# Order of the background modulation jobs, and bank reseeding between the input-projection segments

A Trainium2 kernel in Tile, reviewed for correctness before it was run.

## The reference

~~~python
import math
import jax, jax.numpy as jnp
from jax import lax
import numpy as np
D_MODEL = 2048
BATCH = 1
SEQ = 256
DEPTH = 1
SSM_WIDTH = D_MODEL // 2
SSM_GROUP = 16
SSM_GROUPS = SSM_WIDTH // SSM_GROUP
SSM_STATE = 64
DT_MIN = 0.001
DT_MAX = 0.1
ATTN_HEADS = 8
HEAD_DIM = 128
ATTN_WIDTH = ATTN_HEADS * HEAD_DIM
MOBA_BLOCK = 256
MOBA_TOPK = 3
Q_BLOCK = 128
REL_BUCKETS = 32
REL_MAX_DIST = 128
D_FF = 4 * D_MODEL
N_MOD = 6
EPS = 1e-6
NEG_INF = -1e30
IN_WIDTH = SSM_WIDTH + 3 * ATTN_WIDTH + 2 * D_MODEL
kernel_name = "hybrid_s5_moba_gated_block"
def rms_norm(x, g):
    x32 = x.astype(jnp.float32)
    y = x32 * lax.rsqrt(jnp.mean(x32 * x32, axis=-1, keepdims=True) + EPS)
    return (y * g.astype(jnp.float32)).astype(x.dtype)
def _ssm_combine(lhs, rhs):
    a_re1, a_im1, b_re1, b_im1 = lhs
    a_re2, a_im2, b_re2, b_im2 = rhs
    a_re = a_re2 * a_re1 - a_im2 * a_im1
    a_im = a_re2 * a_im1 + a_im2 * a_re1
    b_re = a_re2 * b_re1 - a_im2 * b_im1 + b_re2
    b_im = a_re2 * b_im1 + a_im2 * b_re1 + b_im2
    return (a_re, a_im, b_re, b_im)
def s5_branch(u, a_re, a_im, log_dt, b_re, b_im, c_re, c_im, d_skip, w_glu, b_glu):
    bsz, seq_len, _ = u.shape
    f32 = jnp.float32
    u32 = u.astype(f32).reshape(bsz, seq_len, SSM_GROUPS, SSM_GROUP)
    a_re = a_re.astype(f32)
    a_im = a_im.astype(f32)
    dt = jnp.exp(log_dt.astype(f32))[:, None]
    mag = jnp.exp(dt * a_re)
    abar_re = mag * jnp.cos(dt * a_im)
    abar_im = mag * jnp.sin(dt * a_im)
    den = a_re * a_re + a_im * a_im
    p_re = abar_re - 1.0
    f_re = (p_re * a_re + abar_im * a_im) / den
    f_im = (abar_im * a_re - p_re * a_im) / den
    b_re = b_re.astype(f32)
    b_im = b_im.astype(f32)
    bbar_re = f_re[..., None] * b_re - f_im[..., None] * b_im
    bbar_im = f_re[..., None] * b_im + f_im[..., None] * b_re
    bu_re = jnp.einsum('blgp,gnp->blgn', u32, bbar_re)
    bu_im = jnp.einsum('blgp,gnp->blgn', u32, bbar_im)
    a_seq_re = jnp.broadcast_to(abar_re, bu_re.shape)
    a_seq_im = jnp.broadcast_to(abar_im, bu_im.shape)
    _, _, s_re, s_im = lax.associative_scan(
        _ssm_combine, (a_seq_re, a_seq_im, bu_re, bu_im), axis=1)
    y = (jnp.einsum('blgn,gpn->blgp', s_re, c_re.astype(f32))
         - jnp.einsum('blgn,gpn->blgp', s_im, c_im.astype(f32)))
    y = y.reshape(bsz, seq_len, SSM_WIDTH) + d_skip.astype(f32) * u32.reshape(bsz, seq_len, SSM_WIDTH)
    y = jax.nn.gelu(y).astype(u.dtype)
    return y * jax.nn.sigmoid(y @ w_glu + b_glu)
def t5_bucket(rel):
    n = jnp.maximum(rel, 0)
    max_exact = REL_BUCKETS // 2
    nf = jnp.maximum(n, 1).astype(jnp.float32)
    large = max_exact + (jnp.log(nf / max_exact) / math.log(REL_MAX_DIST / max_exact)
                         * (REL_BUCKETS - max_exact)).astype(jnp.int32)
    large = jnp.minimum(large, REL_BUCKETS - 1)
    return jnp.where(n < max_exact, n, large)
def moba_attention(q, k, v, rel_bias):
    bsz, seq_len = q.shape[0], q.shape[1]
    n_blk = -(-seq_len // MOBA_BLOCK)
    pad = n_blk * MOBA_BLOCK - seq_len
    n_sel = min(MOBA_TOPK, n_blk - 1)
    q = q.transpose(0, 2, 1, 3)
    k = jnp.pad(k.transpose(0, 2, 1, 3), ((0, 0), (0, 0), (0, pad), (0, 0)))
    v = jnp.pad(v.transpose(0, 2, 1, 3), ((0, 0), (0, 0), (0, pad), (0, 0)))
    kb = k.reshape(bsz, ATTN_HEADS, n_blk, MOBA_BLOCK, HEAD_DIM)
    vb = v.reshape(bsz, ATTN_HEADS, n_blk, MOBA_BLOCK, HEAD_DIM)
    kmean = jnp.mean(kb.astype(jnp.float32), axis=3).astype(k.dtype)
    bias_table = rel_bias.T
    head_ix = jnp.arange(ATTN_HEADS)
    n_qblk = seq_len // Q_BLOCK
    scale = HEAD_DIM ** -0.5
    blk_off = jnp.arange(MOBA_BLOCK)
    def one_block(i):
        b = i // n_qblk
        q0 = (i % n_qblk) * Q_BLOCK
        own = q0 // MOBA_BLOCK
        qc = lax.dynamic_slice_in_dim(lax.dynamic_index_in_dim(q, b, 0, keepdims=False),
                                      q0, Q_BLOCK, axis=1)
        kb_b = lax.dynamic_index_in_dim(kb, b, 0, keepdims=False)
        vb_b = lax.dynamic_index_in_dim(vb, b, 0, keepdims=False)
        q_pos = q0 + jnp.arange(Q_BLOCK)
        k_own = lax.dynamic_index_in_dim(kb_b, own, 1, keepdims=False)
        v_own = lax.dynamic_index_in_dim(vb_b, own, 1, keepdims=False)
        rel_own = q_pos[:, None] - (own * MOBA_BLOCK + blk_off)[None, :]
        s_own = (jnp.einsum('hqd,hsd->hqs', qc, k_own).astype(jnp.float32) * scale
                 + bias_table[:, t5_bucket(rel_own)].astype(jnp.float32))
        s_own = jnp.where(rel_own[None] >= 0, s_own, NEG_INF)
        if n_sel == 0:
            p = jax.nn.softmax(s_own, axis=-1).astype(v.dtype)
            return jnp.einsum('hqs,hsd->hqd', p, v_own)
        gate = jnp.einsum('hqd,hnd->hqn', qc, kmean[b]).astype(jnp.float32)
        gate = jnp.where(jnp.arange(n_blk) < own, gate, NEG_INF)
        _, sel = lax.top_k(gate, n_sel)
        valid = jnp.arange(n_sel) < own
        kg = kb_b[head_ix[:, None, None], sel]
        vg = vb_b[head_ix[:, None, None], sel]
        rel_sel = q_pos[None, :, None, None] - (sel[..., None] * MOBA_BLOCK + blk_off)
        s_sel = (jnp.einsum('hqd,hqksd->hqks', qc, kg).astype(jnp.float32) * scale
                 + bias_table[head_ix[:, None, None, None], t5_bucket(rel_sel)].astype(jnp.float32))
        s_sel = jnp.where(valid[None, None, :, None], s_sel, NEG_INF)
        s = jnp.concatenate([s_sel.reshape(ATTN_HEADS, Q_BLOCK, n_sel * MOBA_BLOCK), s_own], axis=-1)
        p = jax.nn.softmax(s, axis=-1).astype(v.dtype)
        p_sel = p[..., :n_sel * MOBA_BLOCK].reshape(ATTN_HEADS, Q_BLOCK, n_sel, MOBA_BLOCK)
        return (jnp.einsum('hqks,hqksd->hqd', p_sel, vg)
                + jnp.einsum('hqs,hsd->hqd', p[..., n_sel * MOBA_BLOCK:], v_own))
    o = lax.map(one_block, jnp.arange(bsz * n_qblk))
    o = o.reshape(bsz, n_qblk, ATTN_HEADS, Q_BLOCK, HEAD_DIM).transpose(0, 1, 3, 2, 4)
    return o.reshape(bsz, seq_len, ATTN_WIDTH)
def setup_inputs(seed: int = 0) -> dict:
    key = jax.random.key(seed)
    ks = jax.random.split(key, 24)
    f32 = jnp.float32
    nrm = lambda k, shape, s: jax.random.normal(k, shape, f32) * s
    n_idx = jnp.arange(SSM_STATE, dtype=f32)
    a_re = -0.5 + nrm(ks[4], (DEPTH, SSM_GROUPS, SSM_STATE), 0.01)
    a_im = math.pi * n_idx + nrm(ks[5], (DEPTH, SSM_GROUPS, SSM_STATE), 0.01)
    log_dt = jax.random.uniform(ks[6], (DEPTH, SSM_GROUPS), f32,
                                math.log(DT_MIN), math.log(DT_MAX))
    return {
        "x": nrm(ks[0], (BATCH, SEQ, D_MODEL), 1.0),
        "c": nrm(ks[1], (BATCH, D_MODEL), 1.0),
        "rel_bias": nrm(ks[2], (REL_BUCKETS, ATTN_HEADS), 0.5),
        "w_ada": nrm(ks[3], (DEPTH, D_MODEL, N_MOD * D_MODEL), 0.5 * D_MODEL ** -0.5),
        "b_ada": nrm(ks[7], (DEPTH, N_MOD * D_MODEL), 0.02),
        "norm_mix_g": 1.0 + nrm(ks[8], (DEPTH, D_MODEL), 0.02),
        "w_in": nrm(ks[9], (DEPTH, D_MODEL, IN_WIDTH), D_MODEL ** -0.5),
        "ssm_a_re": a_re,
        "ssm_a_im": a_im,
        "ssm_log_dt": log_dt,
        "ssm_b_re": nrm(ks[10], (DEPTH, SSM_GROUPS, SSM_STATE, SSM_GROUP), (2 * SSM_GROUP) ** -0.5),
        "ssm_b_im": nrm(ks[11], (DEPTH, SSM_GROUPS, SSM_STATE, SSM_GROUP), (2 * SSM_GROUP) ** -0.5),
        "ssm_c_re": nrm(ks[12], (DEPTH, SSM_GROUPS, SSM_GROUP, SSM_STATE), (2 * SSM_STATE) ** -0.5),
        "ssm_c_im": nrm(ks[13], (DEPTH, SSM_GROUPS, SSM_GROUP, SSM_STATE), (2 * SSM_STATE) ** -0.5),
        "ssm_d": nrm(ks[14], (DEPTH, SSM_WIDTH), 1.0),
        "w_glu": nrm(ks[15], (DEPTH, SSM_WIDTH, SSM_WIDTH), SSM_WIDTH ** -0.5),
        "b_glu": nrm(ks[16], (DEPTH, SSM_WIDTH), 0.02),
        "w_proj_ssm": nrm(ks[17], (DEPTH, SSM_WIDTH, D_MODEL), SSM_WIDTH ** -0.5),
        "w_proj_attn": nrm(ks[18], (DEPTH, ATTN_WIDTH, D_MODEL), ATTN_WIDTH ** -0.5),
        "w_out": nrm(ks[19], (DEPTH, D_MODEL, D_MODEL), D_MODEL ** -0.5),
        "norm_mlp_g": 1.0 + nrm(ks[20], (DEPTH, D_MODEL), 0.02),
        "w_ff1": nrm(ks[21], (DEPTH, D_MODEL, D_FF), D_MODEL ** -0.5),
        "w_ff2": nrm(ks[22], (DEPTH, D_FF, D_MODEL), D_FF ** -0.5),
        "norm_final_g": 1.0 + nrm(ks[23], (D_MODEL,), 0.02),
    }
def reference(x, c, rel_bias, w_ada, b_ada, norm_mix_g, w_in, ssm_a_re, ssm_a_im, ssm_log_dt,
              ssm_b_re, ssm_b_im, ssm_c_re, ssm_c_im, ssm_d, w_glu, b_glu, w_proj_ssm,
              w_proj_attn, w_out, norm_mlp_g, w_ff1, w_ff2, norm_final_g):
    bsz, seq_len, _ = x.shape
    split_at = [SSM_WIDTH, SSM_WIDTH + ATTN_WIDTH, SSM_WIDTH + 2 * ATTN_WIDTH,
                SSM_WIDTH + 3 * ATTN_WIDTH, SSM_WIDTH + 3 * ATTN_WIDTH + D_MODEL]
    c_act = jax.nn.silu(c)
    for l in range(DEPTH):
        mod = c_act @ w_ada[l] + b_ada[l]
        sh1, sc1, g1, sh2, sc2, g2 = [m[:, None, :] for m in jnp.split(mod, N_MOD, axis=-1)]
        h = rms_norm(x, norm_mix_g[l]) * (1.0 + sc1) + sh1
        proj = h @ w_in[l]
        u, q, k, v, ga, gb = jnp.split(proj, split_at, axis=-1)
        y_ssm = s5_branch(u, ssm_a_re[l], ssm_a_im[l], ssm_log_dt[l], ssm_b_re[l], ssm_b_im[l],
                          ssm_c_re[l], ssm_c_im[l], ssm_d[l], w_glu[l], b_glu[l])
        shp = (bsz, seq_len, ATTN_HEADS, HEAD_DIM)
        y_att = moba_attention(q.reshape(shp), k.reshape(shp), v.reshape(shp), rel_bias)
        merged = (jax.nn.sigmoid(ga) * (y_ssm @ w_proj_ssm[l])
                  + jax.nn.sigmoid(gb) * (y_att @ w_proj_attn[l]))
        x = x + g1 * (merged @ w_out[l])
        h2 = rms_norm(x, norm_mlp_g[l]) * (1.0 + sc2) + sh2
        x = x + g2 * (jnp.square(jax.nn.relu(h2 @ w_ff1[l])) @ w_ff2[l])
    return rms_norm(x, norm_final_g)
_drawn_inputs = setup_inputs
def setup_inputs(seed=0):
    import zlib
    import numpy as np
    out = dict(_drawn_inputs(seed))
    spreads = {}
    factors = {'rel_bias': 3.412,
     'norm_mix_g': 8.0,
     'ssm_a_re': 64.0,
     'ssm_a_im': 64.0,
     'ssm_log_dt': 64.0,
     'ssm_b_re': 64.0,
     'ssm_b_im': 64.0,
     'ssm_c_re': 64.0,
     'ssm_c_im': 64.0,
     'w_glu': 2.732,
     'b_glu': 64.0,
     'norm_mlp_g': 6.184,
     'norm_final_g': 8.323}
    for name, (base, spread) in spreads.items():
        noise = np.random.default_rng([zlib.crc32(name.encode()), seed]).standard_normal(out[name].shape)
        drawn = base * np.exp(spread * noise) if base else spread * noise
        out[name] = __import__('jax').numpy.asarray(drawn.astype(out[name].dtype))
    for name, factor in factors.items():
        out[name] = (out[name] * factor).astype(out[name].dtype)
    return out
~~~

## The kernel before

This version passed the check below.

Parts that the change does not touch are left out, as marked.

~~~python
import math
from itertools import chain as chain_
from contextlib import ExitStack, nullcontext
import numpy as np
import concourse.bacc as bacc
import concourse.bass as bass
import concourse.tile as tile
from concourse import mybir
from concourse.bass_utils import run_bass_kernel_spmd as _run
from concourse.masks import make_identity
F32 = mybir.dt.float32
F32R = mybir.dt.float32r
I32 = mybir.dt.int32
AF = mybir.ActivationFunctionType
OP = mybir.AluOpType
AX = mybir.AxisListType
P = 128
S = 256
D = 2048
KT = D // P
DFF = 8192
H = 8
EPS = 1e-6
NEG = -1e30
MAGIC = 12582912.0
# ... lines 26 to 33 left out
GELU_A = math.sqrt(0.044715)
GELU_B = math.sqrt(2.0 / math.pi)
VL = 383
OFF = 300
HOT = 4000
# ... lines 39 to 41 left out
SC = 0.0
NS = 2
SL = 3
# ... lines 45 to 49 left out
RSA = 1.0
RS1 = .12
RS2 = .6
SEGS = ((2, 0, 2), (3, 0, 4), (4, 0, 4), (0, 2, 6), (1, 2, 6), (2, 2, 8), (3, 4, 8), (4, 4, 10), (0, 6, 10),
        (1, 6, 12), (2, 8, 12), (3, 8, 14), (4, 10, 16), (3, 14, 16), (0, 10, 16), (1, 12, 16), (2, 12, 16))
XP = ((0, 4), (4, 8), (8, 12), (12, 14), (14, 16))
RAT = 1.5
RSS = .43
RPA = .55
RWO = .62
RM = .55
NP = 4
NB = 10
VTT = 126
TW = 9
def _bucket_onehot():
    d = np.arange(256)
    nf = np.maximum(d, 1).astype(np.float32)
    large = 16 + (np.log(nf / np.float32(16)) / np.float32(math.log(8.0)) * np.float32(16)).astype(np.int32)
    b = np.where(d < 16, d, np.minimum(large, 31))
    oh = np.zeros((32, VL), np.float32)
    oh[b, 255 - d] = 1.0
    return oh
class Kern:
    def __init__(self, ctx, tc, a, out):
        self.tc, self.nc, self.a, self.out = tc, tc.nc, a, out
        e = ctx.enter_context
        self.cp = e(tc.tile_pool(name="cp", bufs=1))
        self.big = e(tc.tile_pool(name="big", bufs=1))
        self.wp = e(tc.tile_pool(name="wp", bufs=3))
        self.ps = e(tc.tile_pool(name="ps", bufs=1, space=bass.MemoryType.PSUM))
        self.dr = e(tc.tile_pool(name="dr", bufs=1, space=bass.MemoryType.DRAM))
        self.lanes = {}
        self.early = True
        self.sown = self.seed = None
        self.pool8 = None
        self.last = self.gate = self.hgate = self.agate = None
        self.gates = []
        self.done = []
        self.ring = [None] * 7
        self.tiles = 0
    def hot(self):
        return self.tc.high_priority(offset=HOT)
    def bank(self, name):
        return self.ps.tile([P, 512], F32, name=name, tag="mm", bufs=5)
    def four(self, name):
        if self.pool8 is None:
            return [self.bank(f"{name}{b}") for b in range(4)]
        self.pool8 = not self.pool8
        n = 1 if self.pool8 else 4
        return [(self.bank if b >= 4 - n else self.aux)(f"{name}{b}") for b in range(4)]
    def aux(self, name):
        return self.ps.tile([P, 512], F32, name=name, tag="ax", bufs=3)
    def tmp(self, name):
        return self.bank(name) if self.early else self.aux(name)
    def slot(self, tag, shape, dt=F32, name=None):
        return self.big.tile(shape, dt, name=name or tag, tag=tag, bufs=1)
    def a2(self, name):
        self.ahl = self.slot("AHL", [P, KT, 2, S], F32R, name=name)
        self.ah, self.al = self.ahl[:, :, 0, :], self.ahl[:, :, 1, :]
    def after(self, ins=None):
        return self.tc.issue_after(ins.ins) if ins else nullcontext()
    def pin(self, ins):
        return self.tc.keep_in_program_order(ins)
    def lane(self, name, jobs, rate, credit=0.0):
        self.lanes[name] = [list(jobs), rate, credit]
    def step(self):
        for ln in list(self.lanes.values()):
            ln[2] = min(ln[2] + ln[1], 3.0)
            while ln[0] and ln[2] >= 1.0:
                ln[2] -= 1.0
                ln[0].pop(0)()
    def flush(self, *names):
        for n in names or list(self.lanes):
            while self.lanes[n][0]:
                self.lanes[n][0].pop(0)()
    def raw(self):
        while True:
            e = self.ring.pop(0)
            if e is None:
                self.ring.append(e)
                return self.wp.tile([P, 1024], F32, name="wraw", tag="wraw", bufs=7)
            if self.tiles < e[1]:
                self.ring.append(e)
                return e[0]
    def lend(self, home, until):
        self.ring.append((home, until))
    def lend_x(self, kt, until):
        self.lend(self.x[:, kt:kt + 4, :].rearrange("p k s -> p (k s)"), until)
    def load(self, src, kt, c0):
        w = self.raw()
        self.tiles += 1
        with self.after(self.last if self.early else None):
            self.last = self.fetch = self.nc.sync.dma_start(w, src[kt * P:(kt + 1) * P, c0:c0 + 1024])
        return w
    def split(self, hi, lo, src):
        with self.after(self.hgate):
            h = self.nc.scalar.copy(hi, src)
        with self.after(self.gate):
            s = self.nc.vector.tensor_sub(lo, src, hi.bitcast(F32))
        self.done.append((s, h))
        return s
    def stream(self, src, kts, c0, homes=None):
# ... lines 153 to 156 left out
        for n, (kt, c) in enumerate(tiles):
            with self.tc.high_priority(offset=OFF):
# ... lines 159 to 161 left out
                else:
                    hi = self.wp.tile([P, 1024], F32R, name="whi", tag="whi", bufs=4)
                    lo = self.wp.tile([P, 1024], F32R, name="wlo", tag="wlo", bufs=4)
                self.gate, self.hgate = self.gates.pop(0) if self.gates else (None, None)
                self.split(hi, lo, w)
                self.gate = self.hgate = None
# ... lines 168 to 178 left out
    def tile_t(self, banks, hi, lo, xh, xl, first, last, turn=None, blks=range(8)):
        nc = self.nc
        for blk in blks:
# ... lines 182 to 186 left out
            self.mm = nc.tensor.matmul(o, lo[:, c], xh, start=False, stop=last, skip_group_check=True)
    def gemm_t(self, src, kts, c0, xh, xl, koff=0, mid=None, seeds=None, pre=None, units=None):
        banks = self.seeded("pt", seeds)
        n = len(kts)
        for i, (kt, hi, lo) in enumerate(units or self.stream(src, kts, c0)):
            turn = pre(kt) if pre else None
            if mid and i == n // 2:
                mid()
            self.tile_t(banks, hi, lo, xh[:, kt - koff, :], xl[:, kt - koff, :], not seeds and i == 0, i == n - 1, turn)
        return banks
    def gemm_2(self, src, kts, c0s, xh, xl, pre):
        banks = [[self.bank(f"pt{b}") for b in range(4)], [self.aux(f"pu{b}") for b in range(3)]]
        for i, (kt, hi, lo) in enumerate(self.stream(src, kts, c0s)):
            x, y, last = xh[:, kt, :], xl[:, kt, :], i >= 2 * len(kts) - 2
            self.tile_t(banks[i % 2], hi, lo, x, y, i < 2, last, blks=range(6 if i == 1 else 8))
            if i == 0:
                mm = self.mm
            if i == 1:
                pre((mm, self.mm))
                banks[1].append(self.bank("pu3"))
                self.tile_t(banks[1], hi, lo, x, y, True, last, blks=range(6, 8), turn=self.mm)
        return banks
    def stream2(self, src, kts, c0):
        for k0 in kts[::2]:
            with self.tc.high_priority(offset=OFF):
                w = self.wp.tile([P, 1024], F32, name="wraw", tag="wraw", bufs=7)
# ... lines 213 to 215 left out
                hi = self.wp.tile([P, 1024], F32R, name="whi", tag="whi", bufs=4)
                lo = self.wp.tile([P, 1024], F32R, name="wlo", tag="wlo", bufs=4)
                self.gate, self.hgate = self.gates.pop(0) if self.gates else (None, None)
                self.split(hi, lo, w)
                self.gate = self.hgate = None
            yield k0, hi, lo
            self.step()
    def gemm_w(self, src, kts, c0, x2):
        nc = self.nc
        banks = self.four("pw")
        n = len(kts) // 2
        for i, (k0, hi, lo) in enumerate(self.stream2(src, kts, c0)):
            for b in range(4):
# ... lines 229 to 248 left out
    def gemm_h(self, src, kts, c0, xh, xl, homes, tail, side=3, turns=((), ())):
        nc = self.nc
        banks = [self.bank(f"pn{b}") for b in range(4)]
        n = len(kts)
        def dot(t, s, i, kt, hi, lo):
            at = [z for j, z in turns[t] if i >= j][-1:]
# ... lines 255 to 260 left out
        for i, unit in enumerate(self.stream(src, kts, c0, homes)):
            if i == n - tail - 2:
                self.lanes["ada"][1] = 0.0
            for t in range(2):
                if t and i >= n - tail:
                    held.append((i,) + unit)
                    continue
                for s in range(2):
# ... lines 269 to 278 left out
    def gemm_e(self, src, kts, c0, xh, xl, homes, koff):
        nc = self.nc
        n = len(kts)
        def dot(o, t, c, i, kt, hi, lo, last=None):
            tk, kx = slice(t * P, (t + 1) * P), kt - koff
# ... lines 284 to 289 left out
        for i, unit in enumerate(self.stream(src, kts, c0, homes)):
            held.append((i,) + unit)
            for o, c in first:
                dot(o, 0, c, *held[-1])
# ... lines 294 to 296 left out
        for name, c in (("pe2", slice(0, 512)), ("pe3", slice(512, 768)), ("pe4", slice(768, 1024))):
            o = (self.aux(name) if name == "pe3" else self.bank(name))[:, 0:c.stop - c.start]
            for u in held:
                dot(o, 1, c, *u, last=last)
            then.append((o, c))
        yield then
    def tile_n(self, banks, hi, lo, kt, first, last, turn=None):
        nc = self.nc
        for t in range(2):
            tk = slice(t * P, (t + 1) * P)
            for s in range(2):
# ... lines 308 to 311 left out
                self.mm = nc.tensor.matmul(o, self.ah[:, kt, tk], lo[:, c], start=False, stop=last,
                                           skip_group_check=True)
    def gemm_n(self, src, kts, c0, xh, xl, koff=0, tail=1, seeds=None, pre=None, mid=None):
        nc = self.nc
        banks = self.seeded("pn", seeds)
        n = len(kts)
        held, prev = [], None
        for i, unit in enumerate(self.stream(src, kts, c0)):
            u = (i,) + unit
            held.append(u)
            turn = pre(unit[0]) if pre else None
            if mid and i == n // 2:
                mid()
# ... lines 325 to 351 left out
    def ada_one(self, kt, bank, dones, turns, behind=None):
# ... lines 353 to 355 left out
        for j in (1, 0):
            for i in range(2):
                w = own.pop(0) if own else self.wp.tile([P, 1024], F32, name="wraw", tag="wraw", bufs=7)
                with self.after(self.last):
                    self.last = nc.sync.dma_start(w, self.a["wa0"][kt, j, i])
                ws.append(w.rearrange("p (k n) -> p k n", k=8))
        for j in (1, 0):
            p = bank[:, P * j:P * (j + 1)]
# ... lines 364 to 377 left out
    def ada_two(self, dones):
# ... lines 379 to 382 left out
        def load(j, i):
            w = st[j, i] = own.pop(0)
            with self.after(self.last):
                self.last = nc.sync.dma_start(w, self.a["wa1"][j, i])
        def total(j, i):
            w = st.pop((j, i)).rearrange("p (k n) -> p k n", k=4)
            if i == 0 and j == 1:
                st["p"] = self.bank("adap")
# ... lines 391 to 411 left out
    def ada_job(self, vec, k0, n, done):
        nc, v = self.nc, self.nc.vector
        pc = self.cp.tile([P, 2 * n], F32, name="pc", tag=f"pc{n}", bufs=3)
# ... lines 415 to 419 left out
                ld = nc.sync.dma_start(w, self.a["wat"][r0:r0 + P, (i % 2) * 1024:(i % 2 + 1) * 1024])
            if self.early:
                self.last = ld
        def total(i):
            w = st.pop(i)
            with self.after(self.agate or self.done[-1][0]):
                v.scalar_tensor_tensor(w, w, 1.0, self.cb[:, (i % 2) * 1024:(i % 2 + 1) * 1024], op0=OP.mult,
                                       op1=OP.mult, accum_out=pc[:, i:i + 1])
            if i == 2 * n - 1:
                s = self.cp.tile([P, n], F32, name="pcs", tag=f"pcs{n}", bufs=2)
                v.tensor_add(s, pc[:, 0::2], pc[:, 1::2])
                done(s)
        return [(lambda i=i: load(i), lambda i=i: total(i)) for i in range(2 * n)]
    def ahead(self, units):
        def job(i):
            if i < len(units):
                units[i][0]()
            if i:
                units[i - 1][1]()
        return [lambda i=i: job(i) for i in range(len(units) + 1)]
    def cb_part(self, i, gate=None):
        p = self.aux("adab")
        for k in range(4):
            self.nc.tensor.transpose(p[:, k * P:(k + 1) * P], self.rc[:, 4 * i + k:4 * i + k + 1].to_broadcast([P, P]),
                                     self.ident)
        with self.after(gate):
            self.nc.scalar.copy(self.cb[:, 512 * i:512 * i + 512], p)
    def ada_bcast(self, cols, dst, gate=None):
        p = self.aux("adab")
        for i in range(4):
            with self.after(gate):
                self.nc.tensor.transpose(p[:, i * P:(i + 1) * P], cols[:, i:i + 1].to_broadcast([P, P]), self.ident)
        self.nc.scalar.copy(dst, p)
    def col(self, name, n):
        return self.cp.tile([P, n], F32, name=name, tag=name)
    def consts(self):
        nc, a = self.nc, self.a
        self.mpos = self.col("mpos", 1)
        nc.gpsimd.memset(self.mpos, MAGIC)
        self.half = self.col("half", 1)
        nc.gpsimd.memset(self.half, 0.5)
# ... lines 461 to 486 left out
    def rstd(self, ss, n, name, base=None):
        nc = self.nc
        v = self.cp.tile([P, n], F32, name=name + "v", tag=name + "v")
        s = self.cp.tile([P, n], F32, name=name + "s", tag=name + "s")
        t = self.cp.tile([P, n], F32, name=name + "t", tag=name + "t")
# ... lines 492 to 503 left out
    def norm1(self):
# ... lines 505 to 507 left out
        jk = self.slot("S1", [P, KT, S], name="junk")
        for i, (k0, k1) in enumerate(XP):
            sq = nc.scalar.activation(jk[:, k0:k1], x[:, k0:k1], AF.Square)
            m = (k1 - k0) // 2
            v.tensor_add(jk[:, k0:k0 + m], jk[:, k0:k0 + m], jk[:, k0 + m:k1])
            for k in range(k0, k0 + m):
                with self.after(self.bv if i == 3 else None):
                    nc.tensor.matmul(p, self.ones, jk[:, k], start=k == 0, stop=k1 == KT and k == k0 + m - 1)
            if i == len(XP) - 1:
                for c in (2, 3):
                    self.cb_part(c, sq)
# ... lines 519 to 532 left out
    def scale_x(self, kts):
        x = self.x[:, kts[0]:kts[-1] + 1, :]
        self.nc.vector.tensor_mul(x, x, self.R[:, None, :].to_broadcast([P, len(kts), S]))
    def make_h0(self, kt, A, B):
        nc, v = self.nc, self.nc.vector
        h = self.big.tile([P, 2, S], F32, name="htmp", tag="htmp", bufs=1)
# ... lines 539 to 541 left out
        self.h0 = (v.tensor_sub(self.al[:, kt, :], h[:, 0], self.ah[:, kt, :].bitcast(F32)), hh)
        self.done.append(self.h0)
    def make_h1(self, kts, A, B):
        nc, v = self.nc, self.nc.vector
        for ks in self.pairs(kts):
            o = slice(ks[0], ks[-1] + 1)
            h = self.big.tile([P, 2, S], F32, name="htmp", tag="htmp", bufs=1)
# ... lines 549 to 554 left out
    def bias_prep(self):
# ... lines 556 to 558 left out
        rb = self.cp.tile([32, H], F32, name="rb", tag="rb")
# ... lines 560 to 566 left out
        self.scr = self.dr.tile([P, VL], F32, name="scr")
# ... lines 568 to 627 left out
    def ssm_sines(self, after):
# ... lines 629 to 637 left out
        AB = self.col("AB", 128)
        A = AB.rearrange("p (c k j) -> p c k j", c=2, k=2)
        self.Are, self.Aim = A[:, 0], A[:, 1]
        v.tensor_add(A[:, 0, 0], mag, sh)
        v.tensor_mul(A[:, 1, 0], mag, sn)
        pre = tmp(7)
        v.tensor_add(pre, tmp(4), sh)
        t = tmp(9)
        v.tensor_mul(A[:, 0, 1], A[:, 0, 0], A[:, 0, 0])
# ... lines 647 to 652 left out
    def ssm_ratio(self):
# ... lines 654 to 656 left out
        are, aim = par[:, 0:32], par[:, 32:64]
        pre, pim, t, den = tmp(7), self.Aim[:, 0], tmp(9), tmp(8)
        v.tensor_mul(den, are, are)
        v.tensor_mul(t, aim, aim)
        v.tensor_add(den, den, t)
        v.reciprocal(den, den)
        fr, fi = self.col("fr", 32), self.col("fi", 32)
        v.tensor_mul(fr, pre, are)
        v.tensor_mul(t, pim, aim)
        v.tensor_add(fr, fr, t)
        v.tensor_mul(fr, fr, den)
        v.tensor_mul(fi, pim, are)
        v.tensor_mul(t, pre, aim)
        v.tensor_sub(fi, fi, t)
        v.tensor_mul(fi, fi, den)
# ... lines 672 to 687 left out
    def cmul(self, orr, oi, ar, ai, xr, xi, neg=False):
# ... lines 689 to 691 left out
        t1, t2 = [self.tt[:, i, 0:32 * n] for i in range(2)]
        if len(sh) == 3:
            t1, t2 = [z.rearrange("p (j q) -> p j q", q=16) for z in (t1, t2)]
            bc = lambda s: s[:, :, None].to_broadcast(sh)
# ... lines 696 to 702 left out
    def parts(self, build, part):
        ops = []
        def job(i):
            if i == 0:
                ops.extend(build(part))
            with self.after(self.done[-1][0]):
                for op in ops[2 * i:2 * i + 2]:
                    op()
        return [lambda i=i: job(i) for i in range(3)]
    def ssm_build1(self, part):
        c = self.cmp
# ... lines 714 to 718 left out
        if part == 0:
            return self.cmul(c[:, 2], c[:, 3], self.fr, self.fi, c[:, 0], c[:, 1])
        elif part < 3:
            x = (c[:, 2], c[:, 3]) if part == 1 else (bp[:, 0, :, 3], bp[:, 1, :, 3])
            return self.cmul(bp[:, 0, :, 4 - part], bp[:, 1, :, 4 - part], *A1, *x)
# ... lines 724 to 772 left out
    def ssm_builds(self):
        return ([lambda: None] * 2
                + sum([self.parts(self.ssm_build1, i) for i in (0, 1)], [])
                + sum([self.parts(self.ssm_build3, i) for i in (0, 1)], []) + self.ssm_build4() + [self.bias_load]
                + sum([self.parts(self.ssm_build1, i) for i in (2, 3)], [])
                + [lambda i=i, b=b: self.ssm_build2(i, b) for i in range(2) for b in range(4)])
    def pairs(self, kts):
        return [kts[i:i + 2] for i in range(0, len(kts), 2)]
    def make_h_t(self, x, kts):
        for ks in self.pairs(kts):
# ... lines 783 to 792 left out
    def make_h(self, kts, A, B):
        nc = self.nc
        for ks in self.pairs(kts):
            h = self.big.tile([P, 2, S], F32, name="htmp", tag="htmp", bufs=1)
# ... lines 797 to 801 left out
    def attn1(self, h):
# ... lines 803 to 809 left out
        st = self.cp.tile([P, 6], F32, name="ast", tag="ast", bufs=2)
# ... lines 811 to 834 left out
    def attn_jobs(self):
        def job(*fs):
            def run():
                for f, h in fs:
                    f(h)
            return run
        jobs = [job((self.attn1, 0)), job((self.attn1, 1))]
        for h in range(H):
            jobs.append(job((self.attn2, h)))
            jobs.append(job((self.attn3, h), (self.attn1, h + 2)) if h + 2 < H else job((self.attn3, h)))
        return jobs
    def hop(self, out, q):
# ... lines 847 to 944 left out
    def ssm_gelu(self):
        nc, v = self.nc, self.nc.vector
        for h in range(4):
            y = self.U2[:, h, :]
            t = self.big.tile([P, 512], F32, name="gt", tag="htmp", bufs=1)
# ... lines 950 to 955 left out
    def body(self):
        nc, a, v = self.nc, self.a, self.nc.vector
        with self.hot():
# ... lines 959 to 967 left out
            x = self.x = self.slot("X16", [P, KT, S], name="xt")
            for k0, k1 in XP:
                nc.sync.dma_start(x[:, k0:k1, :], a["xt"][:, k0:k1, :])
            self.ident = self.col("ident", P)
            make_identity(nc, self.ident)
# ... lines 973 to 990 left out
        def mod1(k0, n):
            return (self.ada_job(1, k0, n, fin_scale(1, A1, lambda: self.gmix, k0, n))
                    + self.ada_job(0, k0, n, fin_shift(0, B1, k0, n)))
        def mod2(ch):
            return (self.ada_job(4, 4 * ch, 4, fin_scale(4, A2, lambda: self.gmlp, 4 * ch, 4))
                    + self.ada_job(3, 4 * ch, 4, lambda acc: (fin_shift(3, B2, 4 * ch, 4)(acc), mods.add(ch))))
        mods = set()
        win = a["w_in"][0]
# ... lines 999 to 1024 left out
        def second(i):
            with self.tc.high_priority(offset=OF1):
# ... lines 1027 to 1033 left out
                if i == 1:
                    for w in self.vt:
                        self.lend(w, 34)
                    self.lane("ada", self.ahead(chain) + late, R0, -.3)
                    turns["a"] = self.scopy
                if i == 3:
# ... lines 1040 to 1065 left out
        def evac(homes, banks, after=None):
            for (d, view), bank in zip(homes, banks):
                with self.hot(), self.after(after):
                    after = nc.scalar.copy(d, view(bank))
            return after
        held = []
        def late_evac(after):
            if held:
                return evac(*held.pop(), after=after)
        g1t = {}
        def gcol(vec, ch, acc):
            s = self.cp.tile([P, 4], F32, name="gc", tag=f"gc{ch}", bufs=1)
            v.tensor_add(s, acc, self.bada[vec][:, 4 * ch:4 * ch + 4])
            return s
        def fin_g1(ch):
            def f(acc):
                g1t[ch] = gcol(2, ch, acc)
            return f
        def g1_row(ch):
            while ch not in g1t:
                self.lanes["ada"][0].pop(0)()
            if ch == 0:
                g1t["t"] = self.slot("S4", [P, D], name="g1b")
            self.ada_bcast(g1t[ch], g1t["t"][:, ch * 512:(ch + 1) * 512])
        late = self.ahead(sum([self.ada_job(2, 4 * ch, 4, fin_g1(ch)) for ch in range(4)], [])
                          + mod2(0) + mod2(1) + mod2(2) + mod2(3))
        ready = {0, 1}
        def need(kt):
            while kt not in ready:
                self.lanes["ada"][0].pop(0)()
        cols = (1024, 2048, 3072, 0, 4096)
        begun = set()
        homes = (lambda: qk_home(0), lambda: qk_home(1), v_home, u_home, lambda: g_home(True))
        def sow(which):
            self.sown = self.seeded("pn" if which in (2, 4) else "pt", homes[which]())
            return self.seed
        def qkvu(which, k0, k1, pre=None, after=None, hold=True):
            old = homes[which]() if which in begun else None
            gemm = self.gemm_n if which in (2, 4) else self.gemm_t
            pre = pre or need
            def hook(kt):
                turn = pre(kt)
                if kt == k0 + 2:
                    c = late_evac(self.hcast if k0 == 2 and which == 0 else self.done[-1][1])
                    if after in begun and self.pool8 is not None:
                        with self.after(c):
                            self.gates = [(None, c), (None, sow(after))]
                    elif c:
                        self.gates = [(None, c)]
                return turn
            banks = gemm(win, range(k0, k1), cols[which], self.ah, self.al, seeds=old, pre=hook)
            begun.add(which)
            out = (g_home(False) if which == 4 and k1 == KT else homes[which](), banks)
            if hold:
                held.append(out)
            elif which == 4:
                swap(out, homes[3]())
            else:
                evac(*out)
        def swap(out, seeds):
            self.sown, c = [], None
            for (d, view), bank, (old, sv) in zip(*out, seeds):
                with self.hot():
                    n = self.bank("pt")
                    self.sown.append(n)
                    with self.after(c):
                        c = nc.scalar.copy(sv(n), old)
                    with self.after(c):
                        c = nc.scalar.copy(d, view(bank))
        def units_ug(pre):
            order = [(3, 0), (3, 1), (4, 0), (4, 1), (3, 2), (3, 3), (4, 2), (4, 3)]
            banks = {}
            for i, (kt, hi, lo) in enumerate(self.stream(win, None, [(kt, cols[w]) for w, kt in order])):
                w = order[i][0]
                turn = pre(kt)
                if i == 0:
                    self.gates = [(None, late_evac(turns["a"]))]
# ... lines 1143 to 1148 left out
                if i == 7:
                    with self.after(evac(u_home(), banks[3], self.done[-1][1])):
                        self.gates = [(None, sow(0)), (None, None), (self.hsplit, None)]
            held.append((g_home(True), banks[4]))
            begun.update((3, 4))
        def fin_h(k0):
            fin = fin_shift(0, B1, k0, 2)
            def f(acc):
# ... lines 1157 to 1163 left out
                if k0 == 4:
                    self.lanes["ada"][1] = R1
                if k0 == KT - 2:
                    self.lanes["ada"][1] = R3
                    self.lanes["ssm"][1] = SR2
            return f
        chain = sum([self.ada_job(1, k0, 2, fin_scale(1, A1, lambda: self.gmix, k0, 2))
                     + self.ada_job(0, k0, 2, fin_h(k0)) for k0 in range(4, KT, 2)], [])
        self.lane("ada", [], 0.0)
        pairs = self.gemm_2(win, range(2), cols[0:2], self.ah, self.al, one)
        self.gates = [(None, None)] * 2
        for w in range(2):
            c = evac(qk_home(w), pairs[w])
            begun.add(w)
        self.gates.append((None, c))
        turn = {}
        def early(kt):
            i = turn["n"] = turn.get("n", -1) + 1
            if i < 3:
                return second(i)
            if i == 3:
                turn["t"] = second(i)
                self.early = False
                ready.update((2, 3))
                self.lend_x(0, 52)
                return turn["t"]
        def cc():
            with self.after(self.done[-1][1]):
                self.ssm_cc()
        self.lane("par", [lambda: par(self.ssm_angles), lambda: par(self.ssm_exps), lambda: None, lambda: par(self.ssm_ratio)],
                  1.0)
        self.lane("ssm", [lambda: None] * SL + [self.ssm_load_bc, cc] + self.ssm_builds()[2:], SR1, SC)
        self.pool8 = True
        for n, u in enumerate(SEGS):
            if n == 0:
                qkvu(*u, pre=early)
                units_ug(early)
            if n < 3:
                continue
            qkvu(*u, after=SEGS[n + 1][0] if n < NB else None, hold=n < NB)
            if n == 13:
                self.hop_in()
                self.lane("tab", [lambda: None] * 4 + [lambda: self.ssm_table(0), lambda: self.ssm_table(1),
                                                       lambda: self.ssm_trigs((0, 1))], 0.7)
            if n == NB:
                self.pool8 = None
            if n == 14:
                self.lanes["ada"][1] = R4
        self.flush("ssm", "tab")
        ga = self.ga
        self.asc = ga[:, 1, :, 0:768]
        self.yatt = self.slot("T", [P, 8, S], name="yatt")
        gb = self.slot("S1", [P, 2, 2, 1024], name="gb")
        def scan(b):
            self.ssm_scan(b)
        def table(b):
            self.ssm_table(b)
            self.ssm_trig(b)
        def lend_vt():
            for w in self.wide("VT"):
                self.lend(w, VTT)
        bgl = []
        for b in range(4):
# ... lines 1227 to 1229 left out
            if b:
                bgl.append(lambda b=b: self.ssm_ys(b - 1))
            if b < 2:
                bgl.append(lambda b=b: table(b + 2))
        bgl.append(lambda: self.ssm_ys(3))
        bgl.append(self.ssm_gelu)
        bgl.append(self.hop_out)
        self.lane("m", self.attn_jobs() + [self.ssm_start], RAT, -2.0)
        self.lanes["ada"][1] = RS0
        def to_ssm():
            self.flush("m")
            self.lane("m", bgl, RSS)
            self.lanes["ada"][1] = RSA
        for i in range(1, 4):
            if i > 1:
                self.lanes["ada"][1] = RS1 if i == 2 else RS2
            dst, c0 = ((ga, 4096), (ga, 5120), (gb, 6144), (gb, 7168))[i]
            banks = self.gemm_n(win, range(KT), c0, self.ah, self.al, mid=to_ssm if i == 1 else None)
            for b in range(4):
                nc.scalar.copy(dst[:, i % 2, b // 2, (b % 2) * 512:(b % 2 + 1) * 512], banks[b])
        self.flush("m")
        self.lanes["ada"][1] = RPA
        def sig(t, q):
            d = t[:, q // 2, q % 2]
# ... lines 1254 to 1275 left out
        self.gates = [self.done[-1]]
        units = self.stream(a["w_glu"][0], range(8), 0)
        units = chain_([next(units)], units)
        gated(*part, self.done[-1][0])
        banks = self.gemm_t(a["w_glu"][0], range(8), 0, yy[:, 0], yy[:, 1], units=units)
        gg = self.slot("QT", [P, 2, 8, S], F32R, name="gg")
        sg = self.slot("T", [P, 4, 2, S], name="sg")
# ... lines 1283 to 1311 left out
        self.lane("x", self.load_x(), .25, -.5)
        self.lane("g1", [lambda ch=ch: g1_row(ch) for ch in range(4)], .25)
        self.lanes["ada"][1] = RWO
        x1 = self.x
        xs = self.slot("S1", [P, 2, D], name="xs")
# ... lines 1317 to 1356 left out
        def norm2(t, turn):
            add1(t)
            turn()
            with self.hot():
# ... lines 1361 to 1364 left out
                scaled[t] = [scale2(c, t) for c in range(2)][0]
                trh = []
                for c in range(2):
                    trh.append(self.tmp("trh"))
                    for k in range(4):
                        kt = 4 * c + k
                        self.turned[2 * t + c] = nc.tensor.transpose(
                            trh[c][:, k * P:(k + 1) * P], xs[:, t, kt * P:(kt + 1) * P], self.ident)
            def piece(c):
                tk = slice(t * P, (t + 1) * P)
                with self.hot():
                    h = self.big.tile([P, 4, P], F32, name="htmp", tag="htmp", bufs=1)
                    for k in range(4):
                        kt = 4 * c + k
                        nc.scalar.activation(h[:, k], trh[c][:, k * P:(k + 1) * P], AF.Identity,
                                             scale=A2[:, kt:kt + 1], bias=B2[:, kt:kt + 1])
                    self.split(mh[:, 4 * c:4 * c + 4, tk], ml[:, 4 * c:4 * c + 4, tk], h)
                return self.done[-1]
            return piece
        while not mods >= {0, 1}:
            self.lanes["ada"][0].pop(0)()
        piece0 = norm2(0, lambda: None)
        h00 = piece0(0)
        next(parts)
        h01 = []
        piece1 = norm2(1, lambda: h01.append(piece0(1)))
        h01 = h01[0]
        piece1(0)
        h1 = piece1(1)[0]
        self.gates = [(None, None)] + [(scaled[0], None)] * 2 + [(scaled[0], roots[0])] * 2 + [(h01[0], h00[1])]
        self.gates += [(scaled[1], self.square), (scaled[1], roots[1])]
        g2b = self.slot("S3", [P, D], name="g2b")
        def fin_g2(ch):
            return lambda acc: self.ada_bcast(gcol(5, ch, acc), g2b[:, ch * 512:(ch + 1) * 512])
        late2 = self.ahead(sum([self.ada_job(5, 4 * ch, 4, fin_g2(ch)) for ch in range(4)], []))
        w1, w2 = a["w_ff1"][0], a["w_ff2"][0]
        ffs = {}
        def ff0(part):
            f = ffs[0] = self.slot("QT", [P, 2, 8, S], F32R, name="ff")
            self.pool8 = False
            banks = self.gemm_n(w1, range(8, KT), 0, self.ah, self.al)
            for b in range(4):
                t, s = b // 2, b % 2
                y = part[:, 2 * b:2 * b + 2].rearrange("p k s -> p (k s)")
                v.tensor_add(y, y, banks[b])
                nc.scalar.activation(y, y, AF.Relu)
                p = self.aux("trf")
                for k in range(4):
                    nc.tensor.transpose(p[:, k * P:(k + 1) * P], y[:, k * P:(k + 1) * P], self.ident)
                nc.scalar.activation(y, p, AF.Square)
                o = f[:, :, 4 * s:4 * s + 4, t * P:(t + 1) * P]
                self.split(o[:, 0], o[:, 1], y.rearrange("p (k s) -> p k s", s=P))
        def ff1(g, part=None):
            f = ffs[g] = self.slot(("VT", "QT")[(1 - g if g < 2 else g) % 2], [P, 2, 8, S], F32R, name="ff")
            fr = part if part is not None else self.slot(("T", "SV")[g % 2], [P, 8, S], name="fr")
# ... lines 1420 to 1458 left out
        def ff2(g):
            f = ffs.pop(g)
            for cg in range(1 if g == 7 else 2):
                banks = self.gemm_n(w2, range(8 * g, 8 * g + 8), cg * 1024, f[:, 0], f[:, 1], koff=8 * g)
# ... lines 1463 to 1465 left out
                for b in range(4):
                    t, c = b // 2, slice(cg * 1024 + (b % 2) * 512, cg * 1024 + (b % 2) * 512 + 512)
                    d = acc[:, t, c]
                    if g == 1:
                        nc.scalar.copy(d, banks[b])
                    elif g < 7:
                        v.tensor_add(d, d, banks[b])
                        if g == 6:
# ... lines 1474 to 1485 left out
        parts = []
        self.lanes["ada"][1] = 0.0
        for g in range(NP):
            part = self.slot(("S4", "T", "SV", "S5")[g], [P, 8, S], name="part")
            if g == 2:
                self.pool8 = False
            if g == 0:
                halves = self.gemm_h(w1, range(0, 8), 0, mh, ml, self.homes(4, ("VT", "QT")), 8,
                                     turns=(((5, 3),), ()))
                for t in range(2):
                    banks = next(halves)
                    for b in (2 * t, 2 * t + 1):
                        nc.scalar.copy(part[:, 2 * b:2 * b + 2, :].rearrange("p k s -> p (k s)"), banks[b])
            for i in range(2 if g else 0):
                banks = self.gemm_w(w1, range(0, 8), g * 1024 + i * 512, self.ahl)
                for b in range(4):
                    with self.hot():
                        nc.scalar.copy(part[:, 4 * i + b], banks[b][:, S:2 * S])
                        v.tensor_add(part[:, 4 * i + b], part[:, 4 * i + b], banks[b][:, 0:S])
            parts.append(part)
            if g == 0:
                self.gates = []
                self.agate = h1
                for job in range(4):
                    if self.lanes["ada"][0]:
                        self.lanes["ada"][0].pop(0)()
                self.agate = None
                self.lanes["ada"][1] = max(RM, len(self.lanes["ada"][0]) / (8 * NP - 8))
                with self.after(h1):
                    for c in (2, 3):
                        for t in range(2):
                            scale2(c, t)
                self.put_h(xs, range(8, KT))
        self.flush()
        self.make_h(range(8, KT), A2, B2)
        self.lane("ada", late2, 0.3)
        acc = None
        for i, g in enumerate((1, 0, 2, 3, 4, 5, 6, 7)):
            if g:
                ff1(g, parts[g] if g < NP else None)
            else:
                ff0(parts[0])
            if i == 0:
                continue
            if i == 1:
                acc = self.slot("S1", [P, 2, D], name="y2")
# ... lines 1532 to 1541 left out
_INS = ["x", "rel_bias", "w_in", "w_glu", "w_proj_ssm", "w_proj_attn", "w_out", "w_ff1", "w_ff2", "norm_final_g"]
# ... lines 1543 to 1560 left out
def kernel(**inputs):
# ... lines 1562 to 1566 left out
    for name, arr in host.items():
        arrays[f"in_{name}_dram"] = arr
        aps[name] = nc.dram_tensor(f"in_{name}_dram", arr.shape, mybir.dt.from_np(arr.dtype),
                                   kind="ExternalInput").ap()
    out = nc.dram_tensor("out_0_dram", (1, S, D), F32, kind="ExternalOutput").ap()
# ... lines 1572 to 1576 left out
~~~

## The change

The modulation columns for the late stages are computed by background jobs that load a weight tile and reduce it on the Vector engine. The new `soon` queue puts each reduction on a `due` list, and `settle` emits it at the next step, ahead of that step's new loads, so raw weight buffers are released sooner. Forced progress goes through `pull`, which settles at once. The interleaved copy of `swap`, which evacuates one segment's banks while seeding the next segment's, now runs before every unheld u segment instead of only after the gate segment.

~~~diff
--- before.py
+++ after.py
@@ -79,8 +79,9 @@
         self.wp = e(tc.tile_pool(name="wp", bufs=3))
         self.ps = e(tc.tile_pool(name="ps", bufs=1, space=bass.MemoryType.PSUM))
         self.dr = e(tc.tile_pool(name="dr", bufs=1, space=bass.MemoryType.DRAM))
         self.lanes = {}
+        self.due = []
         self.early = True
         self.sown = self.seed = None
         self.pool8 = None
         self.last = self.gate = self.hgate = self.agate = None
@@ -113,17 +114,20 @@
         return self.tc.keep_in_program_order(ins)
     def lane(self, name, jobs, rate, credit=0.0):
         self.lanes[name] = [list(jobs), rate, credit]
     def step(self):
+        self.settle()
         for ln in list(self.lanes.values()):
             ln[2] = min(ln[2] + ln[1], 3.0)
             while ln[0] and ln[2] >= 1.0:
                 ln[2] -= 1.0
                 ln[0].pop(0)()
     def flush(self, *names):
+        self.settle()
         for n in names or list(self.lanes):
             while self.lanes[n][0]:
                 self.lanes[n][0].pop(0)()
+                self.settle()
     def raw(self):
         while True:
             e = self.ring.pop(0)
             if e is None:
@@ -436,8 +440,20 @@
                 units[i][0]()
             if i:
                 units[i - 1][1]()
         return [lambda i=i: job(i) for i in range(len(units) + 1)]
+    def soon(self, units):
+        def job(u):
+            u[0]()
+            self.due.append(u[1])
+        return [lambda u=u: job(u) for u in units]
+    def settle(self):
+        due, self.due = self.due, []
+        for f in due:
+            f()
+    def pull(self):
+        self.lanes["ada"][0].pop(0)()
+        self.settle()
     def cb_part(self, i, gate=None):
         p = self.aux("adab")
         for k in range(4):
             self.nc.tensor.transpose(p[:, k * P:(k + 1) * P], self.rc[:, 4 * i + k:4 * i + k + 1].to_broadcast([P, P]),
@@ -1082,25 +1098,25 @@
                 g1t[ch] = gcol(2, ch, acc)
             return f
         def g1_row(ch):
             while ch not in g1t:
-                self.lanes["ada"][0].pop(0)()
+                self.pull()
             if ch == 0:
                 g1t["t"] = self.slot("S4", [P, D], name="g1b")
             self.ada_bcast(g1t[ch], g1t["t"][:, ch * 512:(ch + 1) * 512])
-        late = self.ahead(sum([self.ada_job(2, 4 * ch, 4, fin_g1(ch)) for ch in range(4)], [])
+        late = self.soon(sum([self.ada_job(2, 4 * ch, 4, fin_g1(ch)) for ch in range(4)], [])
                           + mod2(0) + mod2(1) + mod2(2) + mod2(3))
         ready = {0, 1}
         def need(kt):
             while kt not in ready:
-                self.lanes["ada"][0].pop(0)()
+                self.pull()
         cols = (1024, 2048, 3072, 0, 4096)
         begun = set()
         homes = (lambda: qk_home(0), lambda: qk_home(1), v_home, u_home, lambda: g_home(True))
         def sow(which):
             self.sown = self.seeded("pn" if which in (2, 4) else "pt", homes[which]())
             return self.seed
-        def qkvu(which, k0, k1, pre=None, after=None, hold=True):
+        def qkvu(which, k0, k1, pre=None, after=None, hold=True, nxt=None):
             old = homes[which]() if which in begun else None
             gemm = self.gemm_n if which in (2, 4) else self.gemm_t
             pre = pre or need
             def hook(kt):
@@ -1117,9 +1133,9 @@
             begun.add(which)
             out = (g_home(False) if which == 4 and k1 == KT else homes[which](), banks)
             if hold:
                 held.append(out)
-            elif which == 4:
+            elif nxt == 3:
                 swap(out, homes[3]())
             else:
                 evac(*out)
         def swap(out, seeds):
@@ -1199,9 +1215,9 @@
                 qkvu(*u, pre=early)
                 units_ug(early)
             if n < 3:
                 continue
-            qkvu(*u, after=SEGS[n + 1][0] if n < NB else None, hold=n < NB)
+            qkvu(*u, after=SEGS[n + 1][0] if n < NB else None, hold=n < NB, nxt=SEGS[n + 1][0] if n + 1 < len(SEGS) else None)
             if n == 13:
                 self.hop_in()
                 self.lane("tab", [lambda: None] * 4 + [lambda: self.ssm_table(0), lambda: self.ssm_table(1),
                                                        lambda: self.ssm_trigs((0, 1))], 0.7)
@@ -1381,9 +1397,9 @@
                     self.split(mh[:, 4 * c:4 * c + 4, tk], ml[:, 4 * c:4 * c + 4, tk], h)
                 return self.done[-1]
             return piece
         while not mods >= {0, 1}:
-            self.lanes["ada"][0].pop(0)()
+            self.pull()
         piece0 = norm2(0, lambda: None)
         h00 = piece0(0)
         next(parts)
         h01 = []
@@ -1395,9 +1411,9 @@
         self.gates += [(scaled[1], self.square), (scaled[1], roots[1])]
         g2b = self.slot("S3", [P, D], name="g2b")
         def fin_g2(ch):
             return lambda acc: self.ada_bcast(gcol(5, ch, acc), g2b[:, ch * 512:(ch + 1) * 512])
-        late2 = self.ahead(sum([self.ada_job(5, 4 * ch, 4, fin_g2(ch)) for ch in range(4)], []))
+        late2 = self.soon(sum([self.ada_job(5, 4 * ch, 4, fin_g2(ch)) for ch in range(4)], []))
         w1, w2 = a["w_ff1"][0], a["w_ff2"][0]
         ffs = {}
         def ff0(part):
             f = ffs[0] = self.slot("QT", [P, 2, 8, S], F32R, name="ff")
@@ -1507,9 +1523,9 @@
                 self.gates = []
                 self.agate = h1
                 for job in range(4):
                     if self.lanes["ada"][0]:
-                        self.lanes["ada"][0].pop(0)()
+                        self.pull()
                 self.agate = None
                 self.lanes["ada"][1] = max(RM, len(self.lanes["ada"][0]) / (8 * NP - 8))
                 with self.after(h1):
                     for c in (2, 3):
~~~

## The check

The check is the build for the chip, then a run in the instruction-level simulator with its race detector on. The run must end, and the outputs must be finite and agree with the reference within bounds. The ways it can end:

A. it passes
B. a data race: two accesses to the same memory (SBUF, PSUM or DRAM) that nothing orders, a PSUM bank conflict among them
C. a semaphore race: a wait that different increments can meet, or an increment or clear that is not ordered with a wait and can change what the wait sees
D. deadlock or hang: instructions wait on each other for ever, whether the build finds the cycle, the simulator stops, or the run times out
E. NaN or inf turns up in an output or on the way
F. wrong values: finite, but they differ from the reference by more than the check allows
G. a read of memory that was never written or still holds another tile's data, or an access out of bounds
H. the build refuses the kernel: no space, an operand or instruction that the hardware rules do not allow, or a check of the builder such as low-precision accumulation
I. the chip stops the program with an error

## The review, before the run

**1. The new swap (PSUM slots).** `SEGS` from index 10 runs v(8,12), u(8,14), g(10,16), u(14,16), q, k, v. With `elif nxt == 3`, unheld segments 10 and 12 swap. Before, only 12 did. Segments 11 and 13 to 16 still use `evac`, and the index is guarded by `n + 1 < len(SEGS)`.

Slots at segment 10: `four` alternates between four "mm" banks and three "ax" plus one "mm". Counting from `self.pool8 = True`, and assuming `units_ug` calls it twice, segment 9 holds 3 ax + 1 mm and segment 10 holds 4 mm.
- The hook at `kt == k0 + 2` evacuates segment 9 through `late_evac`, which frees the fifth mm slot.
- `swap` takes that slot for its first `self.bank("pt")`, copies the seed, then copies bank 0 out. That frees a slot for the second, and so on: 4 + 1 = 5, which fits `bufs=5`.
- With the opposite parity, segment 9's four mm banks would be free, so that fits too.

Segment 12 already did this with four mm banks.

**2. Who consumes `sown`.** `gemm_t` begins with `self.seeded("pt", seeds)`. No step runs between the end of segment 10 and that call, so nothing else can take the banks. Segment 12 to 13 used the same hand-over. `self.pool8 = None` comes after the call and `swap` does not read it.

**3. Seed data and views.** u's last partial sum, segment 6, was evacuated in segment 7's hook, so `old` is complete. The copy-out uses v's view and the seed uses u's `sv(n)`. These are the same home entries that `evac` and `seeded` use.

**4. Written-bits.** ScalarE seeds do not change these bits (the Trainium skill, PSUM page), so every column's bit must already be set. In this stretch the mm slots carry only projection banks whose matmuls cover all 512 columns. After `early` ends, `tmp` moves to aux. The old seeding of segment 11 relied on the same slots.

**5. Load and reduction pairing.** `soon` appends total(i) right after load(i), and `settle` drains in FIFO order. So `st.pop(i)` finds its tile, and the `pc4` accumulators are first written in the same order as before. `settle` swaps the list out first, and the visible finishers do not re-enter it.

**6. Raw buffers in flight.** At rates up to 1, a step runs one ada job. The old total waited for the next job, at rate .12 about eight steps later. The new one comes at the next step. The visible rates that apply to `late` and `late2` are at most 1, apart from the computed drain rate. R3, R4 and RS0 are hidden. Credit is capped at 3, so at most three loads plus one stream load precede the totals, under the seven wraw buffers and the ring of at least seven. A lent home is therefore not rewritten before its total is emitted. The projection-critical `chain` still uses `ahead`.

**7. Forced progress.** `pull` pops before it settles, so an empty lane with one pending total would raise an error. `g1_row` is followed in the lane by all of mod2. `mods >= {0, 1}` is followed by mod2(2) and mod2(3). `need` waits on `chain`, with `late` behind it. None can meet an empty lane. `flush` settles before and after each job, so `make_h(range(8, KT), A2, B2)` sees every column.

**8. Gates.** A total may be emitted in a step of `gemm_h`, after `self.done[-1][0]`. That is an edge to an earlier split, so it makes no cycle as long as the loads between fit the raw buffers (item 6). The four forced jobs still run under `agate`.

**9. Aux use by `fin_g2`.** The broadcast moves by about two steps. A gemm holding three aux banks may delay it, but nothing in that gemm reads `g2b`. The old order already allowed this.

Numerics, shapes and dtypes are unchanged: the same operations run on the same data.

**Least trust:** the segment 10 swap, because `seeded`, `u_home` and `units_ug` are partly hidden. Next is any hidden loop that still pops the ada lane without settling.

A 83%, B 2%, C 1%, D 7%, E 1%, F 3%, G 1%, H 1%, I 1%.

Forecast: A.

## The result

The version passed the check. It also gave the right result on a Trainium2 chip.

## An earlier try

An earlier version of this change read memory that it had not written, or went out of bounds:

~~~text
RuntimeError: Attempt to read data for sbuf tensor B2_113 (id: 24) accessed memory that's uninitialized
~~~

From that version to this one:

~~~diff
--- before.py
+++ after.py
@@ -116,18 +116,19 @@
         self.lanes[name] = [list(jobs), rate, credit]
     def step(self):
         self.settle()
         for ln in list(self.lanes.values()):
             ln[2] = min(ln[2] + ln[1], 3.0)
             while ln[0] and ln[2] >= 1.0:
                 ln[2] -= 1.0
                 ln[0].pop(0)()
     def flush(self, *names):
+        self.settle()
         for n in names or list(self.lanes):
             while self.lanes[n][0]:
                 self.lanes[n][0].pop(0)()
                 self.settle()
     def raw(self):
         while True:
             e = self.ring.pop(0)
             if e is None:
                 self.ring.append(e)
@@ -1108,38 +1109,38 @@
         def need(kt):
             while kt not in ready:
                 self.pull()
         cols = (1024, 2048, 3072, 0, 4096)
         begun = set()
         homes = (lambda: qk_home(0), lambda: qk_home(1), v_home, u_home, lambda: g_home(True))
         def sow(which):
             self.sown = self.seeded("pn" if which in (2, 4) else "pt", homes[which]())
             return self.seed
-        def qkvu(which, k0, k1, pre=None, after=None, hold=True):
+        def qkvu(which, k0, k1, pre=None, after=None, hold=True, nxt=None):
             old = homes[which]() if which in begun else None
             gemm = self.gemm_n if which in (2, 4) else self.gemm_t
             pre = pre or need
             def hook(kt):
                 turn = pre(kt)
                 if kt == k0 + 2:
                     c = late_evac(self.hcast if k0 == 2 and which == 0 else self.done[-1][1])
                     if after in begun and self.pool8 is not None:
                         with self.after(c):
                             self.gates = [(None, c), (None, sow(after))]
                     elif c:
                         self.gates = [(None, c)]
                 return turn
             banks = gemm(win, range(k0, k1), cols[which], self.ah, self.al, seeds=old, pre=hook)
             begun.add(which)
             out = (g_home(False) if which == 4 and k1 == KT else homes[which](), banks)
             if hold:
                 held.append(out)
-            elif which in (2, 4):
+            elif nxt == 3:
                 swap(out, homes[3]())
             else:
                 evac(*out)
         def swap(out, seeds):
             self.sown, c = [], None
             for (d, view), bank, (old, sv) in zip(*out, seeds):
                 with self.hot():
                     n = self.bank("pt")
                     self.sown.append(n)
@@ -1209,19 +1210,19 @@
                   1.0)
         self.lane("ssm", [lambda: None] * SL + [self.ssm_load_bc, cc] + self.ssm_builds()[2:], SR1, SC)
         self.pool8 = True
         for n, u in enumerate(SEGS):
             if n == 0:
                 qkvu(*u, pre=early)
                 units_ug(early)
             if n < 3:
                 continue
-            qkvu(*u, after=SEGS[n + 1][0] if n < NB else None, hold=n < NB)
+            qkvu(*u, after=SEGS[n + 1][0] if n < NB else None, hold=n < NB, nxt=SEGS[n + 1][0] if n + 1 < len(SEGS) else None)
             if n == 13:
                 self.hop_in()
                 self.lane("tab", [lambda: None] * 4 + [lambda: self.ssm_table(0), lambda: self.ssm_table(1),
                                                        lambda: self.ssm_trigs((0, 1))], 0.7)
             if n == NB:
                 self.pool8 = None
             if n == 14:
                 self.lanes["ada"][1] = R4
         self.flush("ssm", "tab")
~~~

## Which parts matter

Each of these was run through the same check:

- the change without its part at lines 123 to 126 (from `for n in names or list(self.lanes):`) of the kernel before: read memory that it had not written, or went out of bounds ("RuntimeError: Attempt to read data for sbuf tensor B2_113 (id: 24) accessed memory that's uninitialized")

## Why

**The drained lane.** The old queue `ahead` makes n + 1 jobs from n units, and the last job is the last `units[i - 1][1]()`. An empty lane therefore meant that every total had been emitted. `soon` makes n jobs, and each ends in `self.due.append(u[1])`. An empty lane can now leave a total unemitted, so every reader that relied on an empty lane needs a `settle()` first.

The reader that matters is `self.make_h(range(8, KT), A2, B2)`, directly after `self.flush()`. `late` ends with `mod2(3)`, and `mod2(3)` ends with `ada_job(3, 12, 4, ...)`. The total of its eighth unit calls `done(s)`, which runs `fin_shift(3, B2, 12, 4)`, the finisher for the last four `B2` columns. The scale job for `A2` comes earlier, which fits the error naming `B2_113`.

The drain rate makes this case likely. It is `max(RM, len(...) / (8 * NP - 8))`, and 8 * 4 - 8 = 24. Groups 1 to 3 give 3 × 2 `gemm_w` calls × 4 units, which is 24 steps. When the second term rules, the lane is paced to empty at about the last step. A total that becomes due there has no later step before the flush. The lane length and its credit are not printed, so the exact step is not counted.

**What the runs decide.** The earlier try had the `settle()` inside the `while` of `flush` but not the one before it. One pass of the loop body would have emitted the pending total, so by reading every lane was already empty and the body never ran. The total stayed on `due`, and `make_h` was traced ahead of the write, so no dependency made `make_h` wait for the write. It failed on `B2_113`.

The run without the part at lines 123 to 126, which drops both calls, failed with the same message. In the passing version the leading `self.settle()` emits that total. Keeping the leading call and dropping only the inner one was not run. By reading, the inner call is needed when the flush itself pops the last load.

**Forced progress.** `pull` settles after its pop, so `while not mods >= {0, 1}` and `while ch not in g1t` see the finishers. By reading, where either loop still has to wait, a bare pop would leave every total on `due`, since nothing inside the loop settles; the loop would pop until the lane was empty and then fail on an empty list. This was not run.

**Raw tiles.** In code order the holder is a background load, then come later stream loads, then the total that releases the tile. `step` settles before it issues new loads. At the printed rates of at most 1, few loads stand between, against seven `wraw` slots. Some rates are not printed, so for those the pass is the evidence.

**The swap.** `nxt == 3` selects segments 10 and 12. Four projection banks plus one seed bank meet `bufs=5`. Each seed copy is followed by the copy that frees the bank the next seed needs, chained through `self.after(c)`. A sixth live bank would have had no slot.

The earlier condition `which in (2, 4)` picked the same two segments and also segment 16, `(2, 12, 16)`. That would have seeded u banks with no u segment left to use them. Whether this alone would fail is not shown, because that try stopped on `B2`.

## On a chip

The version also gave the right result on a Trainium2 chip, so correctness there is shown for that run. The Trainium skill's PSUM page says that the written bits persist from earlier kernels on a core, so the seeded banks depend on matmuls of this kernel having set those bits; how every bank's bits are set is not fully visible in the printed code. No timing was shown, so whether the earlier reductions save time on a chip is open.

## The review in hindsight

The forecast was right, and the step that decided it is in item 7: "`flush` settles before and after each job, so `make_h(range(8, KT), A2, B2)` sees every column." That is the line on which both failing runs turn.

The review gave it one sentence and placed its least trust in the segment 10 swap, then in hidden pops without a settle. Since `soon` leaves a total pending after the lane is empty, the place to work out with numbers was the hand-over from the drained lane to `make_h`. The printed rate divisor of 24 against the 24 steps of groups 1 to 3 shows that the last load can fall in the last step, where, if the other lanes are empty too, only the leading settle helps. The slot count 4 + 1 = 5 for the swap agrees with the pass.

## What to carry to other kernels

When a queue is changed so that emptying it no longer finishes all of its work, list every place that takes an empty queue to mean finished results, and check that the pending half is emitted there. A drain call inside the loop that empties the queue does nothing if the queue is already empty on entry; here that case read `B2` columns before they were written. Where a rate is chosen so that a queue runs out at the end of a stage, count the steps and ask where the last deferred piece lands.
